# A change to a kernel

A Trainium2 kernel in Tile. Each change is traced through the code before it is run; then its result is given, and at the end why.

## The inputs

From the reference program:

~~~python
D_MODEL = 2048
BATCH = 1
SEQ = 256
DEPTH = 1
D_MIX = D_MODEL
RET_HEADS = 4
RET_DK = 256
RET_DV = 256
RET_CHUNK = 128
ROPE_BASE = 10000.0
NSA_HEADS = 8
NSA_KV_GROUPS = 2
NSA_HPG = NSA_HEADS // NSA_KV_GROUPS
NSA_DH = 128
CMP_LEN = 32
CMP_STRIDE = 16
SEL_LEN = 64
SEL_TOPK = 16
SEL_Q_BLOCK = 64
WIN = 512
WIN_Q_BLOCK = 128
N_BRANCH = 3
REL_BUCKETS = 32
REL_MAX_DIST = 128
D_FF = 5632
EPS = 1e-6
NEG = -1e30
FORCE = 1e4
RET_W = RET_HEADS * RET_DV
NSA_W = NSA_HEADS * NSA_DH
KV_W = NSA_KV_GROUPS * NSA_DH
IN_SPLITS = [RET_HEADS * RET_DK, RET_HEADS * RET_DK, RET_W, RET_W, NSA_W,
             KV_W, KV_W, KV_W, KV_W, KV_W, KV_W, NSA_HEADS * N_BRANCH]
D_IN = sum(IN_SPLITS)
kernel_name = "hymba_retnet_nsa_macaron_block"
_drawn_inputs = setup_inputs
def setup_inputs(seed: int = 0) -> dict:
    key = jax.random.key(seed)
    ks = jax.random.split(key, 24)
    f32 = jnp.float32
    def nrm(k, shape, scale):
        return jax.random.normal(k, shape, f32) * scale
    def gain(k, shape):
        return 1.0 + 0.05 * jax.random.normal(k, shape, f32)
    L, dh = CMP_LEN, NSA_DH
    return {
        "x": nrm(ks[0], (BATCH, SEQ, D_MODEL), 1.0),
        "ffn1_norm": gain(ks[1], (DEPTH, D_MODEL)),
        "ffn1_w1": nrm(ks[2], (DEPTH, D_MODEL, D_FF), D_MODEL ** -0.5),
        "ffn1_w3": nrm(ks[3], (DEPTH, D_MODEL, D_FF), D_MODEL ** -0.5),
        "ffn1_w2": nrm(ks[4], (DEPTH, D_FF, D_MODEL), D_FF ** -0.5),
        "mix_norm": gain(ks[5], (DEPTH, D_MODEL)),
        "w_in": nrm(ks[6], (DEPTH, D_MODEL, D_IN), D_MODEL ** -0.5),
        "ret_gn_gain": gain(ks[7], (DEPTH, RET_W)),
        "cmp_pe_k": nrm(ks[8], (DEPTH, L, dh), 0.1),
        "cmp_w1_k": nrm(ks[9], (DEPTH, L, dh, dh), (L * dh) ** -0.5),
        "cmp_w2_k": nrm(ks[10], (DEPTH, dh, dh), dh ** -0.5),
        "cmp_pe_v": nrm(ks[11], (DEPTH, L, dh), 0.1),
        "cmp_w1_v": nrm(ks[12], (DEPTH, L, dh, dh), (L * dh) ** -0.5),
        "cmp_w2_v": nrm(ks[13], (DEPTH, dh, dh), dh ** -0.5),
        "w_out": nrm(ks[14], (DEPTH, D_MIX, D_MODEL), D_MIX ** -0.5),
        "ffn2_norm": gain(ks[15], (DEPTH, D_MODEL)),
        "ffn2_w1": nrm(ks[16], (DEPTH, D_MODEL, D_FF), D_MODEL ** -0.5),
        "ffn2_w3": nrm(ks[17], (DEPTH, D_MODEL, D_FF), D_MODEL ** -0.5),
        "ffn2_w2": nrm(ks[18], (DEPTH, D_FF, D_MODEL), D_FF ** -0.5),
        "rel_bias": nrm(ks[19], (NSA_HEADS, REL_BUCKETS), 0.5),
        "final_norm": gain(ks[20], (D_MODEL,)),
    }
def setup_inputs(seed=0):
    import zlib
    import numpy as np
    out = dict(_drawn_inputs(seed))
    spreads = {}
    factors = {'ret_gn_gain': 3.027, 'cmp_pe_k': 31.297, 'cmp_pe_v': 3.189, 'ffn2_norm': 3.023}
    for name, (base, spread) in spreads.items():
        noise = np.random.default_rng([zlib.crc32(name.encode()), seed]).standard_normal(out[name].shape)
        drawn = base * np.exp(spread * noise) if base else spread * noise
        out[name] = __import__('jax').numpy.asarray(drawn.astype(out[name].dtype))
    for name, factor in factors.items():
        out[name] = (out[name] * factor).astype(out[name].dtype)
    return out
~~~

## The kernel

This version passes the check below.

~~~python
import numpy as np
import concourse.bass as bass
import concourse.tile as tile
from concourse import mybir
from concourse.masks import make_identity
F32 = mybir.dt.float32
F32R = mybir.dt.float32r
BF16 = mybir.dt.bfloat16
AF = mybir.ActivationFunctionType
ALU = mybir.AluOpType
AX = mybir.AxisListType
P = 128
D = 2048
S = 256
FF = 5632
KT = D // P
FB = FF // P
CH = 4
RH = 4
G = 2
HPG = 4
NCMP = 15
EPS = 1e-6
NEG = -1e30
WMAX = 1120
SCALE = 128 ** -0.5
WARM = 10
def _blocks_a(w, cols):
    n = len(cols)
    out = np.empty((n, 4, P, 4, 256), np.float32)
    for i, c in enumerate(cols):
        out[i] = w[:, c:c + 256].reshape(4, 4, P, 256).transpose(0, 2, 1, 3)
    return out.reshape(n * 4, P, 1024)
def _blocks_b(w, c0, rows=None):
    k = w.shape[0]
    return w[:, c0:c0 + 512].reshape(k // 256, 2, P, 512).transpose(0, 2, 1, 3).reshape(k // 256, P, 1024)
def _chunks(w):
    return np.concatenate([_blocks_b(w, 512 * c) for c in range(CH)])
def _layout(i):
    a = {}
    x = i["x"][0]
    a["x"] = np.ascontiguousarray(x)
    a["xt"] = np.ascontiguousarray(x.T.reshape(KT, P, S).transpose(1, 0, 2))
    for f in ("ffn1", "ffn2"):
        both = np.stack([i[f"{f}_{n}"][0].reshape(KT, P, FB, P) for n in ("w1", "w3")])
        first = both[:, :, :, :2].reshape(2, 8, 2, P, 2, P).transpose(1, 3, 2, 4, 0, 5).reshape(8, P, 1024)
        rest = both[:, :, :, 2:].reshape(2, CH, 4, P, FB - 2, P).transpose(4, 1, 3, 2, 0, 5).reshape(-1, P, 1024)
        a[f"{f}_w13"] = np.concatenate([first, rest])
        a[f"{f}_w2"] = _chunks(i[f"{f}_w2"][0])
    a["gains"] = np.ascontiguousarray(
        np.stack([i[n][0].reshape(KT, P).T for n in ("ffn1_norm", "mix_norm", "ffn2_norm")], axis=1))
    w = i["w_in"][0]
    cols = [5120, 5376, 5632, 6144] + [4096 + 256 * j for j in range(4)]
    for h in range(RH):
        cols += [256 * h, 1024 + 256 * h]
    a["win_a"] = _blocks_a(w, cols)
    vg = np.concatenate([w[:, 5888:6144], w[:, 6656:6680]], axis=1)
    a["win_vg"] = np.ascontiguousarray(vg.reshape(4, 4, P, 280).transpose(0, 2, 1, 3).reshape(4, P, 1120))
    a["win_vw"] = _blocks_a(w, [6400])
    a["win_b"] = np.concatenate([_blocks_b(w, c) for c in (2048, 2560, 3072, 3584)])
    wo = i["w_out"][0]
    a["wout"] = _chunks(np.concatenate([wo[1024:], wo[:1024]]))
    for n in "kv":
        a[f"cw1{n}"] = np.ascontiguousarray(
            i[f"cmp_w1_{n}"][0].reshape(2, 4, 4, P, P).transpose(1, 3, 2, 0, 4).reshape(4, P, 1024))
        a[f"cw2{n}"] = np.ascontiguousarray(i[f"cmp_w2_{n}"][0])
    a["pe"] = np.ascontiguousarray(np.stack([i["cmp_pe_k"][0].T, i["cmp_pe_v"][0].T], axis=1))
    a["gn"] = np.ascontiguousarray(i["ret_gn_gain"][0].reshape(8, P).T)
    a["fin"] = np.ascontiguousarray(i["final_norm"])
    a["relb"] = np.ascontiguousarray(np.tile(i["rel_bias"].T, (3, 1)))
    return a
def _bucket(n):
    n = np.maximum(n, 0)
    nf = np.maximum(n, 1).astype(np.float32)
    large = 16 + (np.log(nf / np.float32(16)) / np.float32(np.log(8.0)) * np.float32(16)).astype(np.int32)
    return np.where(n < 16, n, np.minimum(large, 31))
def _constants():
    import ml_dtypes
    c = {}
    half = 128
    inv = np.float32(10000.0) ** (-np.arange(half, dtype=np.float32) / np.float32(half))
    ang = np.arange(S, dtype=np.float32)[None, :] * inv[:, None].astype(np.float32)
    c["cs"] = np.stack([np.cos(ang), np.sin(ang)], axis=1).astype(np.float32)
    lg = np.log(1.0 - 2.0 ** (-5.0 - np.arange(RH)))
    d = np.arange(S)[None, :] - np.arange(P)[:, None]
    dec = np.where(d >= 0, np.exp(np.maximum(d, 0)[None] * lg[:, None, None]), 0.0) / 16.0
    c["dec"] = np.ascontiguousarray(dec.transpose(1, 0, 2)).astype(np.float32)
    r = np.arange(512) - 256
    oh = np.zeros((97, 512), np.float32)
    for part in range(3):
        oh[32 * part + _bucket(r), np.arange(512)] = (r >= 0)
    oh[96] = np.where(r < 0, NEG, 0.0)
    c["oh"] = np.stack([oh, oh[:, ::-1]], axis=1).astype(ml_dtypes.bfloat16)
    q = np.arange(P)[:, None]
    c["cmask"] = (q >= 16 * np.arange(16)[None, :] + 31).astype(np.float32)
    return c
class Weights:
    LOADS, SPLITS = 4, 2
    def __init__(self, nc, pool, specs):
        self.nc, self.pool, self.specs = nc, pool, specs
        self.raw, self.parts = {}, {}
        self.at = self.loaded = self.split = 0
        self.side = {}
    def pieces(self, j, n):
        return [slice(0, n // 2), slice(n // 2, n)] if j == 0 else [slice(0, n)]
    def load(self):
        ap, n = self.specs[self.loaded]
        t = self.pool.tile([P, WMAX], F32, tag="raw", bufs=self.LOADS, name="raw")
        for s in self.pieces(self.loaded, n):
            self.nc.sync.dma_start(t[:, s], ap[:, s])
        self.raw[self.loaded] = t
        self.loaded += 1
    def divide(self):
        j = self.split
        while self.loaded <= j:
            self.load()
        _, n = self.specs[j]
        raw = self.raw.pop(j)
        hi = self.pool.tile([P, WMAX], F32R, tag="hi", bufs=3, name="hi")
        lo = self.pool.tile([P, WMAX], F32R, tag="lo", bufs=3, name="lo")
        for s in self.pieces(j, n):
            self.nc.scalar.copy(hi[:, s], raw[:, s])
            self.nc.vector.tensor_tensor(lo[:, s], raw[:, s], hi[:, s].bitcast(F32), op=ALU.subtract)
        self.parts[j] = (hi, lo)
        self.split += 1
    def later(self, n, fn):
        self.side.setdefault(self.at + n, []).append(fn)
    def next(self):
        n = len(self.specs)
        while self.split < min(n, self.at + 1 + self.SPLITS):
            self.divide()
        while self.loaded < min(n, self.at + self.LOADS):
            self.load()
        for fn in self.side.pop(self.at, []):
            fn()
        got = self.parts.pop(self.at)
        self.at += 1
        return got
def program(tc, I, out):
    nc = tc.nc
    with (
        tc.tile_pool(name="keep", bufs=1) as keep,
        tc.tile_pool(name="wp", bufs=1) as wp,
        tc.tile_pool(name="st", bufs=2) as st,
        tc.tile_pool(name="ps", bufs=4, space=bass.MemoryType.PSUM) as pp,
        tc.tile_pool(name="dr", bufs=1, space=bass.MemoryType.DRAM) as dr,
    ):
        body(tc, nc, I, out, keep, wp, st, pp, dr)
def body(tc, nc, I, out, keep, wp, st, pp, dr):
    def ps(name):
        return pp.tile([P, 512], F32, tag="ps", name=name)
    def pm(name):
        return pp.tile([P, 512], F32, tag="pm", name=name)
    def tt(o, a, b, op):
        return nc.vector.tensor_tensor(o, a, b, op=op)
    specs = []
    def add(name, idx, n=1024):
        specs.append((I[name][idx], n))
    def add_pair(na, a, nb, b):
        for k in range(3):
            add(na, 4 * a + k)
        for k in range(3):
            add(nb, 4 * b + k)
        add(na, 4 * a + 3)
        add(nb, 4 * b + 3)
    def add_ffn(f):
        for t in range(FB * CH):
            add(f"{f}_w13", t)
        for t in range(CH * 22):
            add(f"{f}_w2", t)
    add_ffn("ffn1")
    add_pair("win_a", 0, "win_a", 1)
    for t in range(8, 16):
        add("win_a", t)
    for j, n in enumerate("kv"):
        for t in range(4):
            add("win_a", 16 + 4 * j + t)
            add(f"cw1{n}", t)
    for t in range(24, 32):
        add("win_a", t)
    for t in range(4):
        add("win_vg", t, 1120)
    for t in range(4):
        add("win_vw", t)
    for t in range(16):
        add("win_b", t)
    for h in range(RH):
        for t in range(8):
            add("win_a", 32 + 8 * h + t)
    for t in range(16, 32):
        add("win_b", t)
    for t in range(32):
        add("wout", t)
    add_ffn("ffn2")
    W = Weights(nc, wp, specs)
    xs = keep.tile([P, 2, D], F32, name="xs")
    ident = keep.tile([P, P], F32, name="ident")
    ones = keep.tile([P, P], F32, name="ones")
    gains = keep.tile([P, 3, KT], F32, name="gains")
    mhalf = keep.tile([P, 16], F32, name="mhalf")
    def xt_tile(x, c, name):
        x.append(keep.tile([P, 4, 2, S], F32R, tag=f"x{c}", name=f"{name}c{c}"))
    def split_x(xt, src, xg, gain, eng=nc.vector):
        eng.tensor_tensor(xg, src, gain[:, :, None].to_broadcast(list(xg.shape)), op=ALU.mult)
        nc.scalar.copy(xt[:, :, 0, :], xg)
        tt(xt[:, :, 1, :], xg, xt[:, :, 0, :].bitcast(F32), ALU.subtract)
    x1 = []
    for c in range(CH):
        xt_tile(x1, c, "x1")
    ss1 = st.tile([P, 2, CH], F32, name="ss1", bufs=1)
    def x1_pieces(j):
        return [slice(0, 1), slice(1, 2)] if j == 0 else [slice(0, 2)]
    def x1_load(landed, j, eng=nc.sync):
        for k in x1_pieces(j):
            eng.dma_start(landed[:, j, k, :], I["xt"][:, 2 * j + k.start:2 * j + k.stop, :])
    def x1_split(landed, j):
        for k in range(2):
            c, kc = divmod(2 * j + k, 4)
            raw, gain = landed[:, j, k, :], gains[:, 0, 2 * j + k:2 * j + k + 1]
            hi, lo = x1[c][:, kc, 0, :], x1[c][:, kc, 1, :]
            nc.scalar.activation(hi, raw, AF.Copy, scale=gain)
            nc.vector.scalar_tensor_tensor(lo, raw, gain, hi.bitcast(F32), op0=ALU.mult, op1=ALU.subtract)
    nc.vector.memset(ones, 1.0)
    nc.vector.memset(mhalf, -0.5)
    warm = pm("warm")
    for k in range(WARM):
        nc.tensor.matmul(warm[:, :P], ones, ones, start=True, stop=True)
    def first_loads(fp):
        landed = fp.tile([P, KT, S], F32, tag="late", name="landed").rearrange("p (j k) s -> p j k s", k=2)
        x1_load(landed, 0, nc.scalar)
        nc.scalar.dma_start(gains, I["gains"])
        W.load()
        W.load()
        x1_load(landed, 1)
        W.load()
        x1_load(landed, 2)
        W.load()
        for j in range(3, 8):
            x1_load(landed, j)
        for t in range(2):
            nc.sync.dma_start(xs[:, t, :], I["x"][t * P:(t + 1) * P, :])
        x1_split(landed, 0)
        W.divide()
        W.divide()
        x1_split(landed, 1)
        for j in range(2, 8):
            W.later(j - 2, lambda j=j: x1_split(landed, j))
        for c in range(CH):
            W.later(4 + c, lambda c=c: [sumsq(ss1, t, c) for t in range(2)])
    make_identity(nc, ident)
    def sumsq(ss, t, c):
        junk = st.tile([P, 512], F32, tag="junk", name="junk", bufs=1)
        nc.scalar.activation(junk, xs[:, t, 512 * c:512 * c + 512], AF.Square, accum_out=ss[:, t, c:c + 1])
    def rsqrt(o, v, n, mul, eng=nc.gpsimd):
        eng.tensor_scalar(o, v, mul, EPS, op0=ALU.mult, op1=ALU.add)
        nc.gpsimd.tensor_tensor(o, o, mhalf[:, :n], op=ALU.pow)
    def norm_start(ss, name):
        tot = st.tile([P, 2], F32, tag="tot", name=name + "t")
        nc.vector.tensor_reduce(tot, ss, axis=AX.X, op=ALU.add)
        rs = st.tile([P, 2], F32, tag="rs", name=name + "s")
        rsqrt(rs, tot, 2, 1.0 / D)
        dg = st.tile([P, 2, P], F32, tag="xg", name=name + "d", bufs=3)
        for t in range(2):
            nc.vector.tensor_scalar(dg[:, t, :], ident, rs[:, t:t + 1], None, op0=ALU.mult)
        return rs, dg
    def norm_row(dg, name):
        pr = ps(name + "p")
        nc.tensor.matmul(pr[:, :S], ones, dg.rearrange("p t s -> p (t s)"), start=True, stop=True)
        R = st.tile([P, S], F32, tag="R", name=name + "R", bufs=1)
        nc.vector.tensor_copy(R, pr[:, :S])
        return R
    def transpose_chunk(norm, x, c, t):
        pt = ps("pt")
        pt3 = pt.rearrange("p (j k) -> p j k", j=4)
        for j in range(4):
            nc.tensor.transpose(pt3[:, j, :], xs[:, t, 512 * c + P * j:512 * c + P * j + P], ident)
        xg = st.tile([P, 4, P], F32, tag="xg", name="xg", bufs=3)
        split_x(x[c][:, :, :, t * P:(t + 1) * P], pt3, xg, gains[:, norm, 4 * c:4 * c + 4])
    def tile_a(x, accs, c):
        hi, lo = (w[:, :1024].rearrange("p (k n) -> p k n", k=4) for w in W.next())
        for k in range(4):
            xk = x[c][:, k]
            for f, acc in enumerate(accs):
                cs = slice(f * P, (f + 1) * P)
                nc.tensor.matmul(acc, hi[:, k, cs], xk.rearrange("p j s -> p (j s)"), start=(c == 0 and k == 0),
                                 stop=False, skip_group_check=True)
                nc.tensor.matmul(acc[:, :S], lo[:, k, cs], xk[:, 0, :], start=False, stop=(c == 3 and k == 3),
                                 skip_group_check=True)
    def close_a(accs, dst):
        for f, acc in enumerate(accs):
            nc.scalar.copy(dst[:, f, :], acc[:, S:])
            tt(dst[:, f, :], acc[:, :S], dst[:, f, :], ALU.add)
    def block_a(x, dst, after=None):
        accs = pm("pa"), pm("pa")
        for c in range(CH):
            tile_a(x, accs, c)
            if after:
                after()
        close_a(accs, dst)
    def pair_a(x, da, db):
        aa, ab = [(pm("pa"), pm("pa")) for _ in range(2)]
        for accs, c in [(aa, 0), (aa, 1), (aa, 2), (ab, 0), (ab, 1), (ab, 2), (aa, 3), (ab, 3)]:
            tile_a(x, accs, c)
        close_a(aa, da)
        close_a(ab, db)
    def unit_b(lhs, ntiles, kper, width, held=1):
        acc = pm("p0"), pm("p1")
        def products(i, parts, t):
            hi, lo = (x[:, :kper * width].rearrange("p (k n) -> p k n", k=kper) for x in parts)
            for k in range(kper):
                a, b = lhs(i * kper + k, t)
                first = i == 0 and k == 0
                last = i == ntiles - 1 and k == kper - 1
                nc.tensor.matmul(acc[t][:, :width], a, hi[:, k, :], start=first, stop=False)
                nc.tensor.matmul(acc[t][:, :width], a, lo[:, k, :], start=False, stop=False)
                nc.tensor.matmul(acc[t][:, :width], b, hi[:, k, :], start=False, stop=last)
        for i in range(0, ntiles - held):
            parts = W.next()
            for t in range(2):
                products(i, parts, t)
        kept = []
        for t in range(2):
            for j in range(held):
                if t == 0:
                    kept.append(W.next())
                products(ntiles - held + j, kept[j], t)
        return acc
    def lhs_x(x):
        def f(kt, t):
            c, k = divmod(kt, 4)
            return [x[c][:, k, j, t * P:(t + 1) * P] for j in range(2)]
        return f
    def up_tile(x, kt0, accs):
        nk = 8 // len(accs)
        hi, lo = (w[:, :1024].rearrange("p (k f n) -> p k f n", k=nk, n=P) for w in W.next())
        for k in range(nk):
            kt = kt0 + k
            xk = x[kt // 4][:, kt % 4]
            for f, acc in enumerate(accs):
                nc.tensor.matmul(acc, hi[:, k, f, :], xk.rearrange("p j s -> p (j s)"), start=(kt == 0), stop=False,
                                 skip_group_check=True)
                nc.tensor.matmul(acc[:, :S], lo[:, k, f, :], xk[:, 0, :], start=False, stop=(kt == KT - 1),
                                 skip_group_check=True)
    def ffn(x, get_row, row_at, finish, final=False, first=None):
        with tc.tile_pool(name="ff", bufs=1) as fp:
            hh = fp.tile([P, FB, S], F32R, name="hh")
            hl = [fp.tile([P, FB - KT, S], F32R, name="hl")]
            got = []
            if first:
                first(fp)
            def low(b):
                return hl[0][:, b, :] if b < FB - KT else hl[1][:, b - FB + KT, :]
            def gate(b, acc):
                r = fp.tile([P, 2, S], F32, tag="r", name="r", bufs=2)
                u = fp.tile([P, 2, S], F32, tag="u", name="u", bufs=2)
                for f in range(2):
                    nc.scalar.copy(r[:, f, :], acc[f][:, S:])
                    tt(u[:, f, :], acc[f][:, :S], r[:, f, :], ALU.add)
                def end():
                    tt(u, u, got[0][:, None, :].to_broadcast([P, 2, S]), ALU.mult)
                    nc.scalar.activation(r[:, 0, :], u[:, 0, :], AF.Silu)
                    tt(u[:, 1, :], u[:, 1, :], r[:, 0, :], ALU.mult)
                    nc.scalar.copy(hh[:, b, :], u[:, 1, :])
                    if b == FB - KT:
                        hl.append(fp.tile([P, KT, S], F32R, tag="late", name="hl1"))
                    tt(low(b), u[:, 1, :], hh[:, b, :].bitcast(F32), ALU.subtract)
                if got:
                    end()
                else:
                    W.later(row_at - 7 + b, end)
            W.later(row_at, lambda: got.append(get_row()))
            accs = [pm("up") for _ in range(4)]
            for i in range(8):
                up_tile(x, 2 * i, accs)
            gate(0, accs[:2])
            gate(1, accs[2:])
            for b in range(2, FB):
                accs = pm("pu"), pm("pv")
                for c in range(CH):
                    up_tile(x, 4 * c, accs)
                gate(b, accs)
            def lhs_h(kt, t):
                return hh[:, kt, t * P:(t + 1) * P], low(kt)[:, t * P:(t + 1) * P]
            for c in range(CH):
                finish(c, unit_b(lhs_h, 22, 2, 512, 3 if final and c == CH - 1 else 1))
    rs = {}
    def first_row():
        rs[0] = norm_start(ss1, "n0")
        return norm_row(rs[0][1], "n0")
    def into(x, ss, norm, scale):
        def f(c, p):
            for t in range(2):
                xc = xs[:, t, 512 * c:512 * c + 512]
                if scale == 1.0:
                    tt(xc, xc, p[t], ALU.add)
                else:
                    nc.vector.scalar_tensor_tensor(xc, p[t], scale, xc, op0=ALU.mult, op1=ALU.add)
                sumsq(ss, t, c)
            if c == CH - 1:
                rs[norm] = norm_start(ss, f"n{norm}")
            for t in range(2):
                W.later(t + 1 + (c == CH - 1), lambda t=t: turn(c, t))
            if c < CH - 1:
                W.later(6, lambda: turned(c))
        def turn(c, t):
            if t == 0:
                xt_tile(x, c, f"x{norm + 1}")
            if c == CH - 1:
                transpose_chunk(norm, x, c, t)
                return
            T = st.tile([P, 512], F32, tag="xg", name="T", bufs=3)
            nc.vector.transpose(T, xs[:, t, 512 * c:512 * c + 512])
            to = x[c][:, :, 1, t * P:(t + 1) * P].bitcast(F32)
            for i in range(4):
                for m in range(4):
                    nc.sync.dma_start(to[32 * m:32 * m + 32, :, 32 * i:32 * i + 32],
                                      T[32 * i:32 * i + 32].rearrange("a (q m b) -> m a q b", q=4, m=4)[m])
        def turned(c):
            for k in range(4):
                hi, lo = x[c][:, k, 0, :], x[c][:, k, 1, :]
                gain = gains[:, norm, 4 * c + k:4 * c + k + 1]
                nc.scalar.activation(hi, lo.bitcast(F32), AF.Copy, scale=gain)
                nc.vector.scalar_tensor_tensor(lo, lo.bitcast(F32), gain, hi.bitcast(F32), op0=ALU.mult,
                                               op1=ALU.subtract)
        return f
    oh = keep.tile([97, 2, 512], BF16, name="oh")
    relb = keep.tile([96, 8], F32, name="relb")
    rb = keep.tile([97, 8], BF16, name="rb")
    scr1 = dr.tile([8, 384], F32, name="scr1")
    scr = dr.tile([P, 8, 384], F32, name="scr")
    def bias_rows():
        part = [keep.tile([96, 8], BF16, name=f"part{j}") for j in range(3)]
        for j in range(3):
            nc.vector.tensor_copy(part[j], relb)
            nc.vector.tensor_copy(rb[32 * j:32 * j + 32, :], part[j][32 * j:32 * j + 32, :])
            if j < 2:
                tt(relb, relb, part[j], ALU.subtract)
        nc.vector.memset(rb[96:97, :], 1.0)
        vp = ps("vp")
        nc.tensor.matmul(vp[:8, :], rb, oh[:, 1, :], start=True, stop=True)
        vrow = st.tile([8, 512], F32, tag="junk", name="vrow", bufs=1)
        nc.vector.tensor_copy(vrow[:, :384], vp[:8, :384])
        nc.gpsimd.dma_start(scr1, vrow[:, :384])
    def bias_loads():
        nc.gpsimd.dma_start(relb, I["relb"])
        nc.gpsimd.dma_start(oh, I["oh"])
    W.later(40, bias_loads)
    W.later(60, bias_rows)
    W.later(80, lambda: nc.gpsimd.dma_start(scr, bass.AP(tensor=scr1.tensor, offset=scr1.offset,
                                                         ap=[[0, P], [384, 8], [1, 384]])))
    x2, x3 = [], []
    ss2 = st.tile([P, 2, CH], F32, tag="ss", name="ss2")
    ffn(x1, first_row, 9, into(x2, ss2, 1, 0.5), first=first_loads)
    ss3 = st.tile([P, 2, CH], F32, tag="ss", name="ss3")
    with tc.tile_pool(name="mx", bufs=1) as mp:
        mixer(nc, I, keep, mp, st, scr, oh, rb, ps, W, ident, x2, rs[1][0], lambda: norm_row(rs[1][1], "n1"),
              pair_a, block_a, unit_b, lhs_x(x2), rsqrt, into(x3, ss3, 2, 1.0))
    ss4 = st.tile([P, 2, CH + 1], F32, name="ss4")
    gb = []
    def finish(c, p):
        if not gb:
            gb.append(keep.tile([P, D], F32, tag="x0", name="gb"))
            nc.sync.dma_start(gb[0], I["fin"].partition_broadcast(P))
        gain = gb[0][:, 512 * c:512 * c + 512]
        for t in range(2):
            for n, w in [(0, 512)] if c < CH - 1 else [(0, 256), (1, 256)]:
                cs = slice(512 * c + 256 * n, 512 * c + 256 * n + w)
                xc = xs[:, t, cs]
                nc.vector.scalar_tensor_tensor(xc, p[t][:, 256 * n:256 * n + w], 0.5, xc, op0=ALU.mult, op1=ALU.add)
                junk = st.tile([P, 512], F32, tag="junk", name="junk", bufs=1)
                nc.scalar.activation(junk[:, :w], xc, AF.Square, accum_out=ss4[:, t, c + n:c + n + 1])
            cs = slice(512 * c, 512 * c + 512)
            if c < CH - 1:
                tt(xs[:, t, cs], xs[:, t, cs], gain, ALU.mult)
                continue
            tot = st.tile([P, 1], F32, tag="tot", name="n4t")
            nc.vector.tensor_reduce(tot, ss4[:, t, :], axis=AX.X, op=ALU.add)
            r4 = st.tile([P, 1], F32, tag="rs", name="n4s")
            rsqrt(r4, tot, 1, 1.0 / D)
            tt(xs[:, t, cs], xs[:, t, cs], gain, ALU.mult)
            for k in range(CH):
                x = xs[:, t, 512 * k:512 * k + 512]
                if k % 2:
                    nc.scalar.activation(x, x, AF.Copy, scale=r4)
                else:
                    nc.vector.tensor_scalar(x, x, r4, None, op0=ALU.mult)
                nc.sync.dma_start(out[t * P:(t + 1) * P, 512 * k:512 * k + 512], x)
    ffn(x3, lambda: norm_row(rs[2][1], "n2"), 5, finish, True)
def mixer(nc, I, keep, mp, st, scr, oh, rb, ps, W, ident, x2, rs, get_row, pair_a, block_a, unit_b, lhs, rsqrt, finish):
    later = W.later
    def tt(o, a, b, op):
        return nc.vector.tensor_tensor(o, a, b, op=op)
    def row(r, n):
        return r[:, None, :].to_broadcast([P, n, S])
    cs = mp.tile([P, 2, S], F32, name="cs")
    dec = mp.tile([P, RH, S], F32, name="dec")
    cmask = mp.tile([P, 16], F32, name="cmask")
    pe = mp.tile([P, 2, 32], F32, name="pe")
    gn = mp.tile([P, 8], F32, name="gn")
    w2 = [mp.tile([P, P], F32, name=f"w2{n}") for n in "kv"]
    for t, n in ((pe, "pe"), (cs, "cs"), (w2[0], "cw2k"), (w2[1], "cw2v"), (cmask, "cmask"), (dec, "dec"), (gn, "gn")):
        nc.gpsimd.dma_start(t, I[n])
    bias = mp.tile([P, 8, 272], F32, name="bias")
    bias0 = mp.tile([P, 8, 16], F32, name="bias0")
    diag = bass.AP(tensor=scr.tensor, offset=scr.offset + 127, ap=[[8 * 384 - 1, P], [384, 8], [1, S]])
    nc.gpsimd.dma_start(bias[:, :, 16:], diag)
    def bias_table():
        cp = ps("cp")
        cp4 = cp[:, :256].rearrange("p (t n h) -> p t n h", t=2, n=16)
        for t in range(2):
            for n in range(NCMP):
                c0 = 225 + P * t - 16 * n
                nc.tensor.matmul(cp4[:, t, n, :], oh[:, 0, c0:c0 + P], rb, start=True, stop=True)
        for t, dst in ((0, bias0), (1, bias)):
            nc.vector.memset(dst[:, :, NCMP:16], NEG)
            nc.vector.tensor_copy(dst[:, :, :NCMP], cp4[:, t, :NCMP, :].rearrange("p n h -> p h n"))
    kcat = mp.tile([P, G, 272], F32, name="kcat")
    kw = mp.tile([P, G, S], F32, name="kw")
    vcmp = mp.tile([P, G, P], F32R, name="vcmp")
    wcmp = mp.tile([P, 2, 2, 3, 16], F32R, name="wcmp")
    nq = mp.tile([P, 8, S], F32, tag="nq", name="nq")
    v0 = [mp.tile([P, 2, 256], F32R, name=f"{n}0") for n in ("vs", "vw")]
    v1 = [mp.tile([P, 256], F32, name=f"{n}1") for n in ("vs", "vw")]
    sg = mp.tile([P, 2, 24], F32, name="sg")
    yn = [mp.tile([P, 8, S], F32R, name=n) for n in ("ynh", "ynl")]
    ptc = mp.tile([P, 2, 2, P], F32R, name="ptc")
    nc.gpsimd.memset(vcmp.bitcast(F32), 0.0)
    nc.gpsimd.memset(ptc.bitcast(F32), 0.0)
    nc.gpsimd.memset(kcat[:, :, NCMP:16], 0.0)
    got = []
    later(5, lambda: got.append(get_row()))
    later(11, bias_table)
    kv = mp.tile([P, 2, G, S], F32, tag="t4", name="kv", bufs=3)
    pair_a(x2, kv[:, 0], kv[:, 1])
    R = got[0]
    both = mp.tile([P, 2, 16, 2, 34], F32R, tag="blk", name="blk")
    bh, bl = both[:, :, :, 0], both[:, :, :, 1]
    def blocks(b):
        tt(kv[:, b], kv[:, b], row(R, 2), ALU.mult)
        for src, cols in ((kv[:, b].rearrange("p g s -> p (g s)").rearrange("p (a l) -> p l a", l=16), slice(0, 32)),
                          (pe[:, b, :].rearrange("p (j l) -> p l j", l=16), slice(32, 34))):
            nc.scalar.copy(bh[:, b, :, cols], src)
            tt(bl[:, b, :, cols], src, bh[:, b, :, cols].bitcast(F32), ALU.subtract)
    blocks(0)
    later(2, lambda: blocks(1))
    later(4, lambda: tt(cs, cs, row(R, 2), ALU.mult))
    for dst in (kcat[:, :, 16:], kw):
        block_a(x2, dst)
        tt(dst, dst, row(R, 2), ALU.mult)
    hidT = mp.tile([P, 30], F32, name="hidT")
    hid3 = mp.tile([P, G, 3, 16], F32, name="hid3")
    nc.gpsimd.memset(hid3, 0.0)
    def compress_end(b, ph):
        half = mp.tile([68, 256], F32, tag="L0", name="half", bufs=2)
        nc.vector.tensor_copy(half, ph[:68, :256])
        def turn():
            pt = ps("pht")
            for j in range(2):
                nc.tensor.transpose(pt[:, 68 * j:68 * j + 68], half[:, P * j:P * j + P], ident[:68, :68])
            z = mp.tile([P, 2, 34], F32, tag="z", name="z")
            pt4 = pt[:, :136].rearrange("p (j q a) -> p j q a", j=2, q=2)
            nc.vector.tensor_copy(z, pt4[:, :, 1])
            tt(z, z, pt4[:, :, 0], ALU.add)
            tt(z[:, 0, 32:33], z[:, 0, 32:33], z[:, 1, 33:34], ALU.add)
            a, c = (z[:, j, :32].rearrange("p (g n) -> p g n", g=G) for j in range(2))
            tt(a[:, :, :NCMP], a[:, :, :NCMP], c[:, :, 1:], ALU.add)
            bias_z = z[:, 0, 32:33]
            if b == 0:
                nc.scalar.activation(hidT.rearrange("p (g n) -> p g n", g=G), a[:, :, :NCMP], AF.Silu, bias=bias_z)
            else:
                for k in range(3):
                    nc.scalar.activation(hid3[:, :, k, :NCMP], a[:, :, :NCMP], AF.Silu, bias=bias_z)
        def second():
            po = ps("pcmp")
            if b == 0:
                nc.tensor.matmul(po[:, :30], w2[0], hidT, start=True, stop=True)
                nc.vector.tensor_copy(kcat[:, :, :NCMP], po[:, :30].rearrange("p (g n) -> p g n", g=G))
            else:
                for g in range(G):
                    nc.tensor.matmul(po[:48, g * P:(g + 1) * P], hid3[:, g].rearrange("p k n -> p (k n)"), w2[1],
                                     start=True, stop=True)
                po3 = po[:, :256].rearrange("p (g e) -> p g e", g=G)
                nc.vector.tensor_copy(vcmp[:48], po3[:48])
                tt(vcmp[32:48], po3[32:48], vcmp[32:48].bitcast(F32), ALU.subtract)
        later(1, turn)
        later(3, second)
    ph = [ps("phk"), ps("phv")]
    turns = [(b, i) for b in range(2) for i in range(4)]
    def compress():
        b, i = turns.pop(0)
        hi, lo = (x[:, :1024].rearrange("p (l n) -> p l n", l=4) for x in W.next())
        o = ph[b][:68, :256]
        for l in range(4):
            l0 = 4 * i + l
            blk = both[:, b, l0].rearrange("p q a -> p (q a)")
            nc.tensor.matmul(o, blk, hi[:, l, :], start=(l0 == 0), stop=False)
            nc.tensor.matmul(o, blk, lo[:, l, :], start=False, stop=(l0 == 15))
        if i == 3:
            compress_end(b, ph[b])
    for j in range(4):
        q = nq[:, 2 * j:2 * j + 2, :]
        block_a(x2, q, compress if j < 2 else None)
        nc.vector.scalar_tensor_tensor(q, q, SCALE, row(R, 2), op0=ALU.mult, op1=ALU.mult)
    for j, width in ((0, 280), (1, 256)):
        p = unit_b(lhs, 4, 4, width)
        for t in range(2):
            dst = v1[j] if t else v0[j][:, 0, :]
            nc.vector.tensor_scalar(dst, p[t][:, :256], rs[:, t:t + 1], None, op0=ALU.mult)
            if t == 0:
                nc.vector.scalar_tensor_tensor(v0[j][:, 1, :], p[t][:, :256], rs[:, t:t + 1], dst.bitcast(F32),
                                               op0=ALU.mult, op1=ALU.subtract)
            if j == 0:
                nc.vector.tensor_scalar(sg[:, t, :], p[t][:, 256:280], rs[:, t:t + 1], None, op0=ALU.mult)
    nc.scalar.activation(sg, sg, AF.Exp, scale=-1.0)
    nc.vector.tensor_scalar(sg, sg, 1.0, None, op0=ALU.add)
    nc.vector.reciprocal(sg, sg)
    def attend(h):
        g = h // HPG
        L0 = mp.tile([P, 272], F32, tag="L0", name="L0", bufs=2)
        L1 = mp.tile([P, 528], F32, tag="L1", name="L1", bufs=2)
        mx = mp.tile([P, 2, 3], F32, tag="mx", name="mx", bufs=2)
        sm = mp.tile([P, 2, 3], F32, tag="sm", name="sm", bufs=2)
        cuts = ((L0, (0, 16, 144, 272)), (L1, (0, 16, 272, 528)))
        def scores0():
            p = ps("s0")
            q = nq[:, h, :P]
            nc.tensor.matmul(p[:, :144], q, kcat[:, g, :144], start=True, stop=True)
            nc.tensor.matmul(p[:, 144:272], q, kw[:, g, :P], start=True, stop=True)
            tt(L0[:, :16], p[:, :16], bias0[:, h, :], ALU.add)
            tt(L0[:, 16:].rearrange("p (b k) -> p b k", b=2), p[:, 16:272].rearrange("p (b k) -> p b k", b=2),
               bias[:, h, None, 144:].to_broadcast([P, 2, P]), ALU.add)
            soft(0)
        def scores1():
            p, p2 = ps("s1"), ps("s2")
            q = nq[:, h, P:]
            nc.tensor.matmul(p[:, :272], q, kcat[:, g, :], start=True, stop=True)
            nc.tensor.matmul(p2[:, :256], q, kw[:, g, :], start=True, stop=True)
            tt(L1[:, :272], p[:, :272], bias[:, h, :], ALU.add)
            tt(L1[:, 272:], p2[:, :256], bias[:, h, 16:], ALU.add)
            soft(1)
        def soft(t):
            L, cut = cuts[t]
            nc.vector.tensor_reduce(mx[:, t, 0:1], L[:, :16], axis=AX.X, op=ALU.max, negate=True)
            nc.vector.tensor_reduce(mx[:, t, 1:3], L[:, 16:].rearrange("p (b k) -> p b k", b=2), axis=AX.X,
                                    op=ALU.max, negate=True)
            for b in range(3):
                x = L[:, cut[b]:cut[b + 1]]
                nc.scalar.activation(x, x, AF.Exp, bias=mx[:, t, b:b + 1], accum_out=sm[:, t, b:b + 1])
        def weigh():
            nc.vector.reciprocal(sm, sm)
            tt(sm, sm, sg[:, :, 3 * h:3 * h + 3], ALU.mult)
            xc = mp.tile([P, 2, 16], F32, tag="z", name="xc")
            for t in range(2):
                L, cut = cuts[t]
                for b in range(3):
                    x = L[:, cut[b]:cut[b + 1]]
                    if t == 0 and b == 0:
                        nc.vector.scalar_tensor_tensor(xc[:, 0], x, sm[:, t, b:b + 1], cmask, op0=ALU.mult,
                                                       op1=ALU.mult)
                    elif b == 0:
                        nc.vector.tensor_scalar(xc[:, 1], x, sm[:, t, b:b + 1], None, op0=ALU.mult)
                    else:
                        nc.vector.tensor_scalar(x, x, sm[:, t, b:b + 1], None, op0=ALU.mult)
            wc = wcmp[:, h % 2]
            nc.scalar.copy(wc[:, :, 0::2, :], xc[:, :, None, :].to_broadcast([P, 2, 2, 16]))
            tt(wc[:, :, 1, :], xc, wc[:, :, 0, :].bitcast(F32), ALU.subtract)
        PT0 = mp.tile([P, 2, 2, S], F32R, tag="PT0", name="PT0", bufs=2)
        PT1 = mp.tile([P, 2, P], F32, tag="PT1", name="PT1", bufs=2)
        pc = ptc[:, h % 2]
        def turn():
            a, b = ps("ta"), ps("tb")
            for j, x in enumerate((L0[:, 16:144], L1[:, 16:144], L0[:, 144:], L1[:, 272:400])):
                nc.tensor.transpose(a[:, j * P:(j + 1) * P], x, ident)
            for j, x in enumerate((L1[:, 144:272], L1[:, 400:])):
                nc.tensor.transpose(b[:, j * P:(j + 1) * P], x, ident)
            for t in range(2):
                x = wcmp[:, h % 2, t].bitcast(F32).rearrange("p k n -> p (k n)")
                nc.tensor.transpose(b[:48, (2 + t) * P:(3 + t) * P], x, ident)
            a3 = a.rearrange("p (j q) -> p j q", j=2)
            nc.scalar.copy(PT0[:, 0], a3)
            tt(PT0[:, 1], a3, PT0[:, 0].bitcast(F32), ALU.subtract)
            nc.scalar.copy(PT1, b[:, :256].rearrange("p (j q) -> p j q", j=2))
            nc.vector.tensor_copy(pc[:48], b[:48, 256:].rearrange("p (j q) -> p j q", j=2))
        def values():
            o = ps("o")[:, :S]
            d = slice(g * P, (g + 1) * P)
            def mm(v, p, q0, start=False, stop=False):
                nc.tensor.matmul(o[:, q0:], v, p, start=start, stop=stop, skip_group_check=True)
            for j in range(2):
                for q, k in ((0, 0), (0, 1), (1, 0)):
                    mm(v0[j][:, q, d], PT0[:, k, j, :], 0, start=(j == q == k == 0))
            mm(vcmp[:, g, :], pc.rearrange("p j q -> p (j q)"), 0)
            mm(v1[0][:, d], PT1[:, 0, :], P)
            mm(v1[1][:, d], PT1[:, 1, :], P, stop=True)
            nc.scalar.copy(yn[0][:, h, :], o)
            tt(yn[1][:, h, :], o, yn[0][:, h, :].bitcast(F32), ALU.subtract)
        t0 = 2 + 6 * h
        later(t0, scores0)
        later(t0 + 1, scores1)
        later(t0 + 3, weigh)
        later(t0 + 5, turn)
        later(t0 + 7, values)
    for h in range(8):
        attend(h)
    vr = mp.tile([P, 2, 1024], F32, name="vr")
    for c in range(2):
        p = unit_b(lhs, 8, 2, 512)
        for t in range(2):
            nc.scalar.activation(vr[:, t, 512 * c:512 * c + 512], p[t], AF.Copy, scale=rs[:, t:t + 1])
    y = mp.tile([P, 2048], F32, tag="blk", name="y").rearrange("p (t e) -> p t e", t=2)
    def retain(h):
        qk = mp.tile([P, 2, 2, S], F32, tag="t4", name="qk", bufs=3)
        def rotate(i):
            p = qk[:, i]
            ab = mp.tile([P, 2, 2, S], F32, tag="t4", name="ab", bufs=3)
            tt(ab[:, 0], p, row(cs[:, 0], 2), ALU.mult)
            tt(ab[:, 1], p, row(cs[:, 1], 2), ALU.mult)
            tt(qk[:, i, 0], ab[:, 0, 0], ab[:, 1, 1], ALU.subtract)
            tt(qk[:, i, 1], ab[:, 0, 1], ab[:, 1, 0], ALU.add)
        sT = mp.tile([P, 384], F32, tag="sT", name="sT", bufs=2)
        def decay():
            p = ps("sT")
            for k in range(2):
                nc.tensor.matmul(p[:, :256], qk[:, 1, k, :P], qk[:, 0, k, :], start=(k == 0), stop=(k == 1))
            for k in range(2):
                nc.tensor.matmul(p[:, 256:384], qk[:, 1, k, P:], qk[:, 0, k, P:], start=(k == 0), stop=(k == 1))
            tt(sT[:, :256], p[:, :256], dec[:, h, :], ALU.mult)
            tt(sT[:, 256:], p[:, 256:384], dec[:, h, :P], ALU.mult)
        def values():
            p = ps("yr")
            e = slice(256 * h, 256 * h + 256)
            nc.tensor.matmul(p[:, :256], sT[:, :P], vr[:, 0, e], start=True, stop=True)
            nc.tensor.matmul(p[:, 256:], sT[:, P:256], vr[:, 0, e], start=True, stop=False)
            nc.tensor.matmul(p[:, 256:], sT[:, 256:], vr[:, 1, e], start=False, stop=True)
            mv = st.tile([P, 2, 2], F32, tag="mv", name="mv")
            for t in range(2):
                bn = st.tile([P, 6], F32, tag="bn", name="bn")
                nc.vector.bn_stats(bn, p[:, 256 * t:256 * t + 256])
                nc.vector.bn_aggr(mv[:, t, :], bn)
            r = st.tile([P, 2], F32, tag="gr", name="gr")
            rsqrt(r, mv[:, :, 1], 2, 1.0)
            for t in range(2):
                nc.vector.tensor_scalar(y[:, t, e], p[:, 256 * t:256 * t + 256], mv[:, t, 0:1], r[:, t:t + 1],
                                        op0=ALU.subtract, op1=ALU.mult)
        block_a(x2, qk[:, 0])
        rotate(0)
        block_a(x2, qk[:, 1])
        later(1, lambda: rotate(1))
        later(3, decay)
        later(5, values)
    for h in range(RH):
        retain(h)
    yr = []
    def gate(c, p):
        if c == 0:
            both = mp.tile([P, 2, 4, S], F32R, tag="nq", name="yr0")
        else:
            both = keep.tile([P, 2, 4, S], F32R, tag="x3", name="yr1")
        yr.append([both[:, 0], both[:, 1]])
        for t in range(2):
            s = mp.tile([P, 512], F32, tag="L1", name="gs", bufs=2)
            nc.scalar.activation(s, p[t], AF.Silu, scale=rs[:, t:t + 1])
            yc = y[:, t, 512 * c:512 * c + 512]
            tt(yc, yc, s, ALU.mult)
    def gate_turn(c, j0):
        pt = ps("yt")
        for j in range(2):
            for t in range(2):
                e = 512 * c + P * (j0 + j)
                nc.tensor.transpose(pt[:, S * j + P * t:S * j + P * t + P], y[:, t, e:e + P], ident)
        for j in range(2):
            gain = gn[:, 4 * c + j0 + j:4 * c + j0 + j + 1]
            src = pt[:, S * j:S * j + S]
            hi, lo = (x[:, j0 + j, :] for x in yr[c])
            nc.scalar.activation(hi, src, AF.Copy, scale=gain)
            nc.vector.scalar_tensor_tensor(lo, src, gain, hi.bitcast(F32), op0=ALU.mult, op1=ALU.subtract)
    for c in range(2):
        gate(c, unit_b(lhs, 8, 2, 512))
        later(1, lambda c=c: gate_turn(c, 0))
        later(2, lambda c=c: gate_turn(c, 2))
    def lhs_y(kt, t):
        ts = slice(t * P, (t + 1) * P)
        if kt < 8:
            return yn[0][:, kt, ts], yn[1][:, kt, ts]
        c, k = divmod(kt - 8, 4)
        return yr[c][0][:, k, ts], yr[c][1][:, k, ts]
    for c in range(CH):
        finish(c, unit_b(lhs_y, 8, 2, 512))
def kernel(**inputs):
    import concourse.bacc as bacc
    from concourse.bass_utils import run_bass_kernel_spmd
    arrays = {k: np.ascontiguousarray(v) for k, v in {**_layout(inputs), **_constants()}.items()}
    nc = bacc.Bacc("TRN2", target_bir_lowering=False, num_devices=1)
    I = {k: nc.dram_tensor(f"in_{k}", v.shape, mybir.dt.from_np(v.dtype), kind="ExternalInput").ap()
         for k, v in arrays.items()}
    out = nc.dram_tensor("out_y", (S, D), F32, kind="ExternalOutput").ap()
    with tile.TileContext(nc) as tc:
        program(tc, I, out)
    r = run_bass_kernel_spmd(nc, [{f"in_{k}": v for k, v in arrays.items()}], core_ids=[0])
    return np.asarray(r.results[0]["out_y"]).reshape(1, S, D)
~~~

## The check

Each version is built for the chip and then run in the instruction-level simulator with its race detector on. The run must end, and the outputs must be finite and agree with the reference within bounds. A version can fail by a data race, a semaphore race, a deadlock, NaN or inf, wrong values, a read of memory that it has not written, or a refusal by the build. The simulator fills memory that was never written with NaN and refuses most reads of bytes that still belong to an earlier tile. Tile gives a tile its slot at its first write; tiles of one tag take their slots in the order in which the code first writes them, while other ready work may be reordered; a deadlock over slots is found when the kernel is built. The race detector takes semaphore waits and drains, with what follows from them, as order. Queue order serves between TensorE's matmuls and transposes, except in the row-tile case below; on another engine it does not order a compute instruction's write after an earlier compute instruction's read, whatever the distance. It also counts as data races, when nothing orders them, two engines on one PSUM bank and 32-partition quadrant, reads included; two matmuls from different row tiles of one tiling mode into one bank and quadrant; and two Pool instructions in which different Q7 cores both read or both write the same 16 partitions, the cores being counted from each operand's start partition. A wait on an engine's compute instruction covers its earlier compute instructions. Most reads of SBUF or PSUM bytes last written under another tensor's name are refused, padding included.

## Change 1, to the kernel above

~~~diff
--- before.py
+++ after.py
@@ -36,20 +36,27 @@
     return w[:, c0:c0 + 512].reshape(k // 256, 2, P, 512).transpose(0, 2, 1, 3).reshape(k // 256, P, 1024)
 def _chunks(w):
     return np.concatenate([_blocks_b(w, 512 * c) for c in range(CH)])
+def _turned():
+    d = np.arange(2048)
+    c, q, m, r = d // 512, d // 128 % 4, d // 32 % 4, d % 32
+    return np.where(c < 3, 512 * c + 128 * m + 32 * q + r, d)
 def _layout(i):
     a = {}
+    turned = _turned()
     x = i["x"][0]
     a["x"] = np.ascontiguousarray(x)
     a["xt"] = np.ascontiguousarray(x.T.reshape(KT, P, S).transpose(1, 0, 2))
     for f in ("ffn1", "ffn2"):
-        both = np.stack([i[f"{f}_{n}"][0].reshape(KT, P, FB, P) for n in ("w1", "w3")])
+        order = turned if f == "ffn2" else slice(None)
+        both = np.stack([i[f"{f}_{n}"][0][order].reshape(KT, P, FB, P) for n in ("w1", "w3")])
         first = both[:, :, :, :2].reshape(2, 8, 2, P, 2, P).transpose(1, 3, 2, 4, 0, 5).reshape(8, P, 1024)
         rest = both[:, :, :, 2:].reshape(2, CH, 4, P, FB - 2, P).transpose(4, 1, 3, 2, 0, 5).reshape(-1, P, 1024)
         a[f"{f}_w13"] = np.concatenate([first, rest])
         a[f"{f}_w2"] = _chunks(i[f"{f}_w2"][0])
     a["gains"] = np.ascontiguousarray(
-        np.stack([i[n][0].reshape(KT, P).T for n in ("ffn1_norm", "mix_norm", "ffn2_norm")], axis=1))
-    w = i["w_in"][0]
+        np.stack([i[n][0][o].reshape(KT, P).T for n, o in (("ffn1_norm", slice(None)), ("mix_norm", turned),
+                                                           ("ffn2_norm", turned))], axis=1))
+    w = i["w_in"][0][turned]
     cols = [5120, 5376, 5632, 6144] + [4096 + 256 * j for j in range(4)]
     for h in range(RH):
         cols += [256 * h, 1024 + 256 * h]
@@ -346,6 +353,7 @@
             hh = fp.tile([P, FB, S], F32R, name="hh")
             hl = [fp.tile([P, FB - KT, S], F32R, name="hl")]
             got = []
+            stages.append(lambda: fp.tile([P, 8, P], F32, name="stage"))
             if first:
                 first(fp)
             def low(b):
@@ -387,7 +395,9 @@
     def first_row():
         rs[0] = norm_start(ss1, "n0")
         return norm_row(rs[0][1], "n0")
+    stages = []
     def into(x, ss, norm, scale):
+        stage = {}
         def f(c, p):
             for t in range(2):
                 xc = xs[:, t, 512 * c:512 * c + 512]
@@ -401,7 +411,7 @@
             for t in range(2):
                 W.later(t + 1 + (c == CH - 1), lambda t=t: turn(c, t))
             if c < CH - 1:
-                W.later(6, lambda: turned(c))
+                W.later(11, lambda: turned(c))
         def turn(c, t):
             if t == 0:
                 xt_tile(x, c, f"x{norm + 1}")
@@ -410,18 +420,21 @@
                 return
             T = st.tile([P, 512], F32, tag="xg", name="T", bufs=3)
             nc.vector.transpose(T, xs[:, t, 512 * c:512 * c + 512])
-            to = x[c][:, :, 1, t * P:(t + 1) * P].bitcast(F32)
+            if t == 0:
+                stage[c] = stages[-1]()
             for i in range(4):
-                for m in range(4):
-                    nc.sync.dma_start(to[32 * m:32 * m + 32, :, 32 * i:32 * i + 32],
-                                      T[32 * i:32 * i + 32].rearrange("a (q m b) -> m a q b", q=4, m=4)[m])
+                W.later(4 * t + i, lambda i=i: spread(c, t, T, i))
+        def spread(c, t, T, i):
+            for m in range(4):
+                nc.sync.dma_start(stage[c][32 * m:32 * m + 32, 4 * t + i, :],
+                                  T[32 * i:32 * i + 32, P * m:P * m + P])
         def turned(c):
+            raw = stage[c].rearrange("p i (k s) -> p k i s", k=4)
             for k in range(4):
-                hi, lo = x[c][:, k, 0, :], x[c][:, k, 1, :]
+                hi, lo = (x[c][:, k, j, :].rearrange("p (i s) -> p i s", i=8) for j in range(2))
                 gain = gains[:, norm, 4 * c + k:4 * c + k + 1]
-                nc.scalar.activation(hi, lo.bitcast(F32), AF.Copy, scale=gain)
-                nc.vector.scalar_tensor_tensor(lo, lo.bitcast(F32), gain, hi.bitcast(F32), op0=ALU.mult,
-                                               op1=ALU.subtract)
+                nc.scalar.activation(hi, raw[:, k], AF.Copy, scale=gain)
+                nc.vector.scalar_tensor_tensor(lo, raw[:, k], gain, hi.bitcast(F32), op0=ALU.mult, op1=ALU.subtract)
         return f
     oh = keep.tile([97, 2, 512], BF16, name="oh")
     relb = keep.tile([96, 8], F32, name="relb")
@@ -453,6 +466,7 @@
     ffn(x1, first_row, 9, into(x2, ss2, 1, 0.5), first=first_loads)
     ss3 = st.tile([P, 2, CH], F32, tag="ss", name="ss3")
     with tc.tile_pool(name="mx", bufs=1) as mp:
+        stages.append(lambda: mp.tile([P, 8, P], F32, tag="t4", name="stage", bufs=3))
         mixer(nc, I, keep, mp, st, scr, oh, rb, ps, W, ident, x2, rs[1][0], lambda: norm_row(rs[1][1], "n1"),
               pair_a, block_a, unit_b, lhs_x(x2), rsqrt, into(x3, ss3, 2, 1.0))
     ss4 = st.tile([P, 2, CH + 1], F32, name="ss4")
~~~

### Trace

1. Hunks in order.
   - `_turned`: a 2048-long row order, identity for columns from 1536 up.
   - `_layout`: `turned` is applied to the ffn2 `w1`/`w3` rows, to all `w_in` rows, and to the mix and ffn2 gains.
   - `ffn`: appends a factory for `stage`, [P, 8, P] F32, 4096 bytes, in pool "ff".
   - `into`: adds a dict `stage`; `turned` moves from 6 tiles later to 11.
   - `turn`: no direct DMAs; it takes a stage at t = 0 and queues `W.later(4 * t + i, ...)`.
   - `spread`: four DMAs from `T` into `stage[c]`.
   - `turned`: reads `stage[c]` and writes both halves of `x[c]`.
   - Mixer pool: a second factory, tag "t4", bufs 3.

2. Does the row order match the data? `nc.vector.transpose` works on 32×32 blocks, so T[32i+a, 32B+b] is token 32i+b, feature 512c+32B+a. `spread` sends columns 128m..128m+127 (B = 4m+k) to partitions 32m.., slot 4t+i. Partition 32m+a, group k, therefore holds feature 512c+128m+32k+a. Position d = 512c+128k+32m+a maps under `_turned` to 512c+128m+32k+a. The two agree. Chunk 3 uses `transpose_chunk` and the order is identity there. `gains` follows the same order, and ffn1 uses `slice(None)`.

3. Does `turned` place tokens rightly? `"p i (k s) -> p k i s"` with k = 4 gives s = 32. The destination `"p (i s) -> p i s"` with i = 8 puts token 32(4t+i)+s = 128t+32i+s in place. Shapes are [P, 8, 32] on both sides, and all operands are SBUF F32 or F32R. Agreed.

4. Space, in bytes per partition, rounding small tiles to 32.
   - keep: 16384 + 512 + 512 + 192 + 64 + 32768 + 2048 + 32 + 32 + 96 = 52640.
   - wp: 10 × 4480 = 44800.
   - st: 32 + 2048 + 64 + 64 + 6144 + 1024 + 64 + 128 + 3 × 64 = 9760.
   - ff: 45056 + 28672 + 16384 + 4096 + 4096 + 4096 = 102400.
   - Sum: 209600, against about 208 KiB. It fits by about 3200. In the mixer, the stage takes a t4 slot of the same 4096 bytes (`kv` is 2·2·256·4), so nothing grows.

5. Timing of the calls. `later(n, fn)` appends to `self.side[self.at + n]`. `next()` runs `for fn in self.side.pop(self.at, [])` and only after the loop does `self.at += 1`. For chunks 0 to 2, `f(c, p)` queues `turn(c, 0)` at A+1 and `turn(c, 1)` at A+2, where A is `at` after the chunk's last tile. Hence `turn` itself runs inside that loop.

6. First trip, ffn1, c = 0, t = 0. With `at` = A+1 the list for A+1 has been popped already, so the key is gone. `turn` writes `T`, calls `stages[-1]()`, then queues i = 0 with n = 4·0+0 = 0. Does the zero-delay entry run? `setdefault(self.at + 0, [])` makes a new list under A+1, while the loop iterates over the popped one. The loop ends, `at` becomes A+2, and key A+1 is never looked up again. So `spread(c, 0, T, 0)` is never called.

7. The other entries: t = 0, i = 1, 2, 3 land at A+2, A+3, A+4. The second `turn`, at A+2, queues n = 4..7, landing at A+6..A+9. All seven run. They write stage slots 1 to 7; slot 0 (tokens 0 to 31) is written by nothing else, since `stage[c]` is written in `spread` alone.

8. At A+11 `turned(0)` runs `nc.scalar.activation(hi, raw[:, k], ...)` with `raw` covering i = 0..7, so it reads slot 0 on all 128 partitions. Whose bytes are they? `stage` is tag "stage" in "ff", one slot, with no earlier tile of that tag in ffn1. Nothing printed writes slot 0 there, so the bytes were never written (or, if the pool placed them over older bytes, belong to another name). Either way the read is of unwritten memory, on every schedule. ScalarE meets it first; the VectorE `scalar_tensor_tensor` reads the same bytes after.

9. Can Python order save it? `next()` calls `divide` and `load` before the pop, and neither runs side functions. No second loop drains leftovers at the end of a step. The loss recurs for c = 1 and 2, and again in the mixer.

10. Tag "xg" with bufs 3: is there a slot cycle? In the mixer a chunk is 8 tiles. The T tiles of c = 0 are last read at A+4 and A+9; the next chunk's T tiles are first written at A+9 and A+10. The one at A+9 takes the third slot, the one at A+10 reuses the first T's slot, already read. At chunk 3, `dg` takes the third slot, and `transpose_chunk` at A+10 and A+11 reuses slots last read at A+4 and A+9. Code order is consistent, so no cycle.

11. Mixer chunk 2: A is the end of chunk 2, and chunk 3 takes tiles A..A+7. The `spread` calls at A+8 and A+9, and `turned(2)` at A+11, come inside ffn2, after `with tc.tile_pool(name="mx"...)` has ended. `x[2]` is first needed at `up_tile` i = 4, tile A+12, so the order for the consumer holds. The stage, however, lives in a closed pool whose space "ff" may take over. The Trainium skill does not say what an access after closure does; this is a second suspicion, unsettled by the printed lines. Did the old code have it? It wrote into `x[c]`, in `keep`, at `turn`, so it did not.

12. Races: the stage DMAs are ordered before `turned` by Tile's tile tracking, and writes of different slots are disjoint. The single stage slot in ffn1 is reread only by `turned(c)` at A+11, before the next chunk's stage at A+23. No race found.

13. Ranking: the lost zero-delay spread is certain and shows first in ffn1, chunk 0, when `turned` reads slot 0 of `stage`. The unwritten bytes hold NaN, so the failure could be reported as NaN, but the root is a read of never-written memory. The closed-pool use might be refused earlier, at build, but nothing printed shows that. The forecast is that the run will stop at a read of memory not written.

Verdict before the run: it reads memory that it has not written, or goes out of bounds (chance of passing: 3 in 100).

### Result

The version read memory that it had not written, or went out of bounds.

~~~text
RuntimeError: Attempt to read data for sbuf tensor stage_5095 (id: 739) accessed memory that's partially uninitialized
~~~

## Trying a fix

Step 6 already found this fault: the refused `stage_5095` is the tile whose slot 0 is lost when `W.later(4 * t + i, ...)` gives delay 0. A repair needs every delay to be at least 1. Step 11's suspicion needs mending too: mixer chunk 2 must finish by A+7, before pool "mx" closes.

~~~diff
--- before.py
+++ after.py
@@ -412,5 +412,5 @@
                 W.later(t + 1 + (c == CH - 1), lambda t=t: turn(c, t))
             if c < CH - 1:
-                W.later(11, lambda: turned(c))
+                W.later(7, lambda: turned(c))
         def turn(c, t):
             if t == 0:
@@ -424,5 +424,5 @@
                 stage[c] = stages[-1]()
             for i in range(4):
-                W.later(4 * t + i, lambda i=i: spread(c, t, T, i))
+                W.later(1 + t + i // 2, lambda i=i: spread(c, t, T, i))
         def spread(c, t, T, i):
             for m in range(4):
~~~

The t = 0 spreads now run at A+2 and A+3, those of t = 1 at A+4 and A+5, two per tile, so all eight slots are written before `turned` at A+7. In the mixer A+7 is the last tile of chunk 3, so every stage access falls inside the pool's life. No tile grows; by count the mixer keeps only about 100 bytes free. A hidden fault in the reordered rows or the slots remains possible but looks unlikely. Chance of passing: 88 in 100.

The patched version passed the check.

The run confirms that delays of at least 1 let all eight slots be written before `turned`; the patched version was not run on a chip. It cures the fault but gives up one spread per tile for two. "must finish by A+7" is unproven: a tile placed over the stage waits for its last use, so closing the pool alone does not demand it. Neither hunk was tested alone. "A repair needs every delay to be at least 1" is too strict: calling `spread` for i = 0 directly from `turn`, or having `next` also run entries added under the current key before it raises `self.at`, would stop the loss too. Neither was run.

## Why change 1 failed

The rule comes from the code of `later` and `next`: an entry queued from inside the side-function loop with delay 0 goes under a key already popped, and `self.at` then moves past it. The message supplies only the refusal. Before the change `turn` issued its DMAs itself, so nothing was queued from inside that loop, and `turned` came by a delay set in `f`.

A chip would be harmed too (not run): four DMAs for each of chunks 0 to 2, in ffn1 and again in the mixer (24 in all), would be missing from the program, and tokens 0 to 31 of those chunks would get whatever bytes lay in slot 0.

The trace in hindsight. Steps 5 and 6 decided it, and both hold. Recounted, the seven surviving calls, the 209600-byte sum with about 3200 left, the token order and the "xg" reuse at A+9 and A+10 hold as well.

Step 8 left the bytes' history open, offering two readings; "uninitialized" fits the first, bytes that nothing had written. Step 11's doubt about accesses after `with tc.tile_pool(name="mx"...)` has ended did not show as a refusal at the build: the failing version has such accesses and reached the simulator, where it stopped on missing writes; the patched version ends its stage accesses at A+7. Overlap alone is no race there, since Tile makes a later tile wait for the last use of the earlier one on its bytes.

To carry over. When a change queues deferred work from inside a deferred callback, compute the smallest delay and check whether the queue's current list has already been popped; a delay of zero here drops the work silently. Then count that every slot the later reader covers is still written.
